# A change to a kernel

A Trainium2 kernel in raw Bass. Each change is traced through the code before it is run; then its result is given, and at the end why.

## The inputs

From the reference program:

~~~python
D_MODEL = 1024
BATCH = 1
SEQ = 1024
DEPTH = 2
DEC_BATCH = 8
DEC_SEQ = 1
PAST_LEN = 2048
PAGE_SIZE = 128
A_HEADS = 4
A_DK = 128
A_DV = 128
HGRN_CHUNK = 64
B_HEADS = 8
B_KV_HEADS = 2
B_GROUP = B_HEADS // B_KV_HEADS
B_HD = 64
L_CMP = 32
D_CMP = 16
CMP_HID = 64
L_SLC = 64
N_SEL = 16
WINDOW = 512
Q_BLOCK = 128
SEL_FORCE = 1e9
CONV_DIM = D_MODEL
CONV_W = 3
D_FF = 2816
EPS = 1e-6
N_A = (DEPTH + 1) // 2
N_C = DEPTH // 2
AB_MIX = A_HEADS * A_DV + B_HEADS * B_HD
KV_W = 2 * B_KV_HEADS * B_HD
AB_SPLIT = (A_HEADS * A_DK, A_HEADS * A_DK, A_HEADS * A_DV, A_HEADS * A_DV,
            B_HEADS * B_HD, KV_W, KV_W, KV_W, 3 * B_HEADS)
AB_IN = sum(AB_SPLIT)
kernel_name = 'hgrn2_nsa_shortconv_convffn_step'
_drawn_inputs = setup_inputs
def setup_inputs(seed: int = 0) -> dict:
    key = jax.random.key(seed)
    ks = iter(jax.random.split(key, 32))
    def nrm(shape, scale):
        return jax.random.normal(next(ks), shape, jnp.float32) * scale
    def gain(shape):
        return 1.0 + nrm(shape, 0.05)
    n_pages = PAST_LEN // PAGE_SIZE
    n_used = DEC_BATCH * n_pages
    n_pool = (5 * n_used + 3) // 4
    wb = min(WINDOW, PAST_LEN)
    page_table = jax.random.permutation(next(ks), n_pool)[:n_used].reshape(DEC_BATCH, n_pages).astype(jnp.int32)
    return {
        'x_prompt': nrm((BATCH, SEQ, D_MODEL), 1.0),
        'x_sample': nrm((DEC_BATCH, DEC_SEQ, D_MODEL), 1.0),
        'cache_cmp_kv': nrm((n_pool, PAGE_SIZE, N_A, 2, B_KV_HEADS, B_HD), 1.0),
        'cache_slc_kv': nrm((n_pool, PAGE_SIZE, N_A, 2, B_KV_HEADS, B_HD), 1.0),
        'state_win_kv': nrm((N_A, DEC_BATCH, wb, 2, B_KV_HEADS, B_HD), 1.0),
        'state_hgrn': nrm((N_A, DEC_BATCH, A_HEADS, A_DK, A_DV), 0.5),
        'state_sconv': nrm((N_C, DEC_BATCH, CONV_W - 1, CONV_DIM), 1.0),
        'state_ffn': nrm((DEPTH, DEC_BATCH, CONV_W - 1, 2 * D_FF), 1.0),
        'page_table': page_table,
        'norm_mix': gain((DEPTH, D_MODEL)),
        'norm_ffn': gain((DEPTH, D_MODEL)),
        'norm_final': gain((D_MODEL,)),
        'ab_w_in': nrm((N_A, D_MODEL, AB_IN), D_MODEL ** -0.5),
        'ab_w_out': nrm((N_A, AB_MIX, D_MODEL), AB_MIX ** -0.5),
        'hgrn_lb_logits': nrm((N_A + 1, A_HEADS * A_DK), 0.5),
        'hgrn_norm': gain((N_A, A_HEADS * A_DV)),
        'cmp_pe': nrm((N_A, 2, L_CMP, B_HD), 0.5),
        'cmp_w1': nrm((N_A, 2, L_CMP * B_HD, CMP_HID), (L_CMP * B_HD) ** -0.5),
        'cmp_w2': nrm((N_A, 2, CMP_HID, B_HD), CMP_HID ** -0.5),
        'c_w_in': nrm((N_C, D_MODEL, 3 * CONV_DIM), D_MODEL ** -0.5),
        'c_conv': nrm((N_C, CONV_W, CONV_DIM), CONV_W ** -0.5),
        'c_w_out': nrm((N_C, CONV_DIM, D_MODEL), CONV_DIM ** -0.5),
        'ffn_up': nrm((DEPTH, D_MODEL, 2 * D_FF), D_MODEL ** -0.5),
        'ffn_conv': nrm((DEPTH, CONV_W, 2 * D_FF), CONV_W ** -0.5),
        'ffn_down': nrm((DEPTH, D_FF, D_MODEL), D_FF ** -0.5),
    }
def setup_inputs(seed=0):
    import zlib
    import numpy as np
    out = dict(_drawn_inputs(seed))
    spreads = {}
    factors = {}
    for name, (base, spread) in spreads.items():
        noise = np.random.default_rng([zlib.crc32(name.encode()), seed]).standard_normal(out[name].shape)
        drawn = base * np.exp(spread * noise) if base else spread * noise
        out[name] = __import__('jax').numpy.asarray(drawn.astype(out[name].dtype))
    for name, factor in factors.items():
        out[name] = (out[name] * factor).astype(out[name].dtype)
    return out
~~~

## The kernel

This version passes the check below. Parts that the changes do not touch are left out, as marked.

~~~python
from contextlib import ExitStack, contextmanager
import numpy as np
import concourse.bass as bass
from concourse import mybir
F32 = mybir.dt.float32
F16 = mybir.dt.float16
I32 = mybir.dt.int32
ALU = mybir.AluOpType
ACT = mybir.ActivationFunctionType
AX_X = mybir.AxisListType.X
ds = bass.ds
P = 128
# ... lines 13 to 17 left out
NC = T // P
# ... lines 19 to 25 left out
HB, HD = 8, 64
PAST, PAGE = 2048, 128
NPG = PAST // PAGE
NPOOL = 160
WIN = 512
CMP, STRIDE = 32, 16
NCP = T // STRIDE - 1
NCS = PAST // STRIDE - 1
NBLK = PAST // 64 + 1
STEPS = STRIDE // 2
# ... lines 36 to 42 left out
class Chain:
    def __init__(self, engine, sem):
        self.engine, self.sem, self.base, self.k = engine, sem, 0, 0
    def up(self, instruction):
        instruction.then_inc(self.sem, 1)
        self.k += 1
    def settle(self):
        self.engine.wait_ge(self.sem, self.base + self.k)
    def link(self, instruction):
        self.up(instruction)
        self.settle()
    @contextmanager
    def turns(self, count, per):
        start = self.base + self.k
        with self.engine.Fori(0, count) as i:
            self.base, self.k = i * per + start, 0
            yield i
            assert self.k == per, f"the body raises {self.k} times, not {per}"
        self.base, self.k = start + count * per, 0
# ... lines 62 to 83 left out
def program(nc, x, wk8, wdn, small, cst, hmask, s_hgrn, wgate, pages, cmp_t, slc_kt, slc_v, win_kt, win_v, state_win,
            w1, w2, pe_t, csn, bias_w, bias_s, tri, table, table_c, s_ff, w_ff, s_sc, w_sc,
            o_y, o_hgrn_p, o_hgrn_s, o_cmp_p, o_slc_p, o_win_p, o_cmp_s, o_slc_s, o_win_s, o_sc, o_ff):
    with ExitStack() as ctx:
        def sb(name, shape, dt=F32):
            return ctx.enter_context(nc.sbuf_tensor(name, shape, dt))
        def sem(name):
            return ctx.enter_context(nc.semaphore(name))
# ... lines 92 to 99 left out
        pg = sb("pg", [1, NB * NPG], I32)
# ... lines 101 to 120 left out
        VH = reg(o + 10248, NC + 2, P)
        AM = reg(o + 11528, 2, (LEV + 1) * P)
        AT = reg(o + 13576, 2, P)
        KN = reg(o + 13832, 2, P)
        OT = reg(o + 14088, TT)
        S = reg(o + 15120, P)
        EE = reg(o + 15248, NC)
        VMs = reg(o + 11528, NB, P)[0:NB]
        WG = sb("WG", [P, KD, 3 * HB])
        HM = sb("HM", [P, LEV + 1, P])
        KVT = reg(8256, 4, TT)
        VSL, VWN = reg(12384, NC, P), reg(13408, NC, P)
        SNT = reg(14432, 6, P)
        GT = reg(15200, NC + 1, 3 * HB)
# ... lines 135 to 141 stand in the diff
        KCP, VCP = reg(28736, P), reg(29888, P)
        TMP = reg(30672, 512)[0:64]
        HID = [reg(n, 512)[0:64] for n in (31184, 14432)]
        W2 = reg(31696, 2, HD)[0:64]
        PB = reg(31824, 2)[0:64]
        PEX = reg(31828, 2, CMP)
        PBT = reg(31892, 2, 2)[0:64]
        QB = reg(30016, NB, NB * HB)
        KW = hT[:, :, :].rearrange("p a b -> p (a b)")[:, 0:NB * WIN].rearrange("p (b n) -> p b n", b=NB)
        VW = hT[:, :, :].rearrange("p a b -> p (a b)")[:, NB * WIN:2 * NB * WIN].rearrange(
            "p (b t n) -> p b t n", b=NB, t=WIN // P)
        KB = [reg(19520 + n * PAST, PAST) for n in range(2)]
        VB = [reg(23616 + n * PAST, NPG, P) for n in range(2)]
        TRI, TA, TB = (reg(23616 + n * 1089, NBLK, NBLK)[0:64] for n in range(3))
        SX, SB = reg(15416, PAST + 1)[0:64], reg(17465, PAST + 1)[0:64]
        PTS, PTW = reg(17465, NPG, 64), reg(27712, WIN // P, 64)
# ... lines 158 to 191 left out
        HN = reg(0, KD, TT)
# ... lines 193 to 210 left out
        exp_here = sem("exp_here")
        g_here = sem("g_here")
        sl_in = sem("sl_in")
        vm_here = sem("vm_here")
        sn_here = sem("sn_here")
        so_here = sem("so_here")
        at_here = sem("at_here")
        oc_here = sem("oc_here")
        s_here = sem("s_here")
        ot_here = sem("ot_here")
        ot_sq = sem("ot_sq")
        mix_here = sem("mix_here")
        sn_out = sem("sn_out")
        s_out = sem("s_out")
        half_used = sem("half_used")
        nat_out = sem("nat_out")
# ... lines 227 to 232 stand in the diff
        bias_in = sem("bias_in")
        tri_in = sem("tri_in")
        qb_zero = sem("qb_zero")
        qb_here = sem("qb_here")
        sx_max = sem("sx_max")
        sx_exp = sem("sx_exp")
        pc_here = sem("pc_here")
        kb_in = [sem(f"kb_in{n}") for n in range(2)]
        kb_sw = [sem(f"kb_sw{n}") for n in range(2)]
        kb_used = sem("kb_used")
        vb_in = [sem(f"vb_in{n}") for n in range(2)]
        vb_sw = [sem(f"vb_sw{n}") for n in range(2)]
        vb_used = sem("vb_used")
# ... lines 246 to 297 left out
        def wait_full(e, u, i=None, per=0):
            e.wait_ge(ps_full, at(i, per, u - 1))
        def wait_free(e, u, i=None, per=0):
            e.wait_ge(ps_free[u % 2], at(i, per // 2, u // 2))
        def wait_emptied(e, u, i=None, per=0):
            wait_free(e, u + 2, i, per)
# ... lines 304 to 316 left out
        def parts_unit(q):
            u = U_H + (q // 2) * HEAD_PS
            return U_C if q == NB else u + (17 if q % 2 else 6)
        def kv_unit(q):
            u = U_H + (q // 2) * HEAD_PS
            return U_C + 1 if q == NB else u + (19 if q % 2 else 9)
# ... lines 323 to 338 left out
        def spans(i):
            return ((1, slice((NC - 1 - i) * P, T)), (2, slice(T + (4 - min(i, 4)) * P, T + 640)),
                    (0, slice(T + 640, T + 640 + NCP)))
        def pages_of(engine, part, first, what, dst, signal, free):
            pages = [engine.value_load(pg[0:1, ds(first + n, 1)], min_val=0, max_val=NPOOL - 1) for n in part]
            free()
            for n, page in zip(part, pages):
                src = what[ds(page, 1)]
                src = src.rearrange("a p b -> p a b" if len(what.shape) == 3 else "a p k b -> p (a k) b")
                engine.dma_start(dst(n), src).then_inc(signal, 16)
        def key_page(engine, part, signals, i, b):
            pages_of(engine, part, i * (2 * NPG) + b * NPG, slc_kt,
                     lambda j: KB[b].unsqueeze(1)[:, :, j * P:(j + 1) * P], signals[b],
                     lambda: engine.wait_ge(kb_used, at(i, 2, b + 1)))
        def value_page(engine, part, signals, i, b):
            pages_of(engine, part, i * (2 * NPG) + b * NPG, slc_v, lambda j: VB[b][:, j:j + 1, :], signals[b],
                     lambda: engine.wait_ge(vb_used, at(i, 2, b + 1)))
        SP_PART, ACT_PART, POOL_PART = range(0, 5), range(5, 10), range(10, NPG)
        HW_PAGES = 16 * (len(SP_PART) + len(ACT_PART))
        SW_PAGES = 16 * len(POOL_PART)
        def samples(engine, load, part, signals, turns=(0, NB // 2)):
# ... lines 360 to 367 left out
        def split_high(act, c, i=None, per=0, width=D):
            n = c % 2
            act.wait_ge(w_in[n], at(i, 8 * per, 16 * ((W_M + c) // 2 + 1)))
            act.activation(W2H[:, n, 0, 0:width], W[:, n, 0:width], ACT.Copy, scale=UNIT).then_inc(wh_here, 1)
        def split_low(dve, c, i=None, per=0, width=D):
            n = c % 2
            dve.wait_ge(wh_here, at(i, per, c + 1))
            dve.scalar_tensor_tensor(W2H[:, n, 1, 0:width], W[:, n, 0:width], UNIT, W2H[:, n, 0, 0:width],
                                     ALU.mult, ALU.subtract).then_inc(w_split, 1)
        @block.sync
        def _(sp):
            for k in range(KD):
                sp.dma_start(xT[:, k, :], x[:, k, :]).then_inc(x_in[k], 16)
            sp.dma_start(cs[:, :, :], cst).then_inc(c_in, 16)
            sp.dma_start(sm[:, :], small).then_inc(c_in, 16)
            sp.dma_start(HM[:, :, :], hmask).then_inc(c_in, 16)
            sp.dma_start(WG[:, :, :], wgate).then_inc(c_in, 16)
            sp.dma_start(pg[:, :], pages).then_inc(c_in, 16)
# ... lines 386 to 402 stand in the diff
                    wait_full(sp, U_H + h * HEAD_PS + k)
                    sp.dma_start(W[:, w % 2, 0:D], wk8[w + 2]).then_inc(w_in[w % 2], 16)
                wait_full(sp, parts_unit(2 * h))
                pages_in(2 * h + 1)
                if h + 1 < HA:
                    wait_full(sp, parts_unit(2 * h + 1))
                    pages_in(2 * h + 2)
            for n in range(6):
                wait_full(sp, kv_tile[n])
                sp.dma_start(W[:, n % 2, 0:D], wk8[W_KV + n + 2]).then_inc(w_in[n % 2], 16)
            wait_full(sp, U_G)
            sp.wait_ge(mix_here, HA)
            sp.dma_start(CSN, csn).then_inc(vec_in, 16)
            sp.dma_start(BW, bias_w).then_inc(vec_in, 16)
# ... lines 417 to 431 left out
            def after_tiles(name, index, following):
                c, n = STEP[name], PLAN_N[name]
                with sp.Fori(0, n // 2 - 1) as i:
                    for k in range(2):
                        sp.wait_ge(w_split, at(i, 2, c + k + 1))
                        sp.dma_start(W[:, k, 0:D].unsqueeze(1),
                                     wk8[ds(i * 2 + (index + 2 + k), 1)].rearrange("a p n -> p a n")
# ... lines 439 to 442 left out
            def after_down(name, chunks, following):
                c = STEP[name]
                with sp.Fori(0, KD - 1) as i:
                    for k in range(2):
                        sp.wait_ge(w_split, at(i, 2, c + k + 1))
                        sp.dma_start(W[:, k, :].unsqueeze(1), chunks[ds(i * 2 + 2 + k, 1)].rearrange("a p n -> p a n")
# ... lines 449 to 485 left out
            sp.wait_ge(snat_out, 16 * 6)
            sp.wait_ge(win_copied, 16)
            sp.wait_ge(sn_out, 16 * 5)
            sp.wait_ge(s_out, 16 * 5)
        @block.gpsimd
        def _(pool):
            pool.memset(eps[:, 0:1], EPS).then_inc(ps_free[0], 1)
            pool.memset(eps[:, 1:2], 0.0).then_inc(ps_free[1], 1)
            pool.memset(eps[:, 2:3], 0.0).then_inc(acc_here, 2)
            pool.memset(eps[:, 3:4], 0.0).then_inc(sn_out, 16)
            pool.memset(eps[:, 4:5], 0.0).then_inc(s_out, 16)
            pool.memset(eps[:, 5:6], 0.0).then_inc(st_here, 2)
            pool.memset(eps[:, 6:7], 0.0).then_inc(z_here, 1)
            pool.memset(eps[:, 7:8], 0.0).then_inc(cy_here, 1)
            pool.memset(eps[:, 8:9], 0.0).then_inc(kb_used, 2)
            pool.memset(eps[:, 9:10], 0.0).then_inc(vb_used, 2)
            for h in range(HA):
                u = U_H + h * HEAD_PS
                pool.dma_start(SL, s_hgrn[:, ds(h, 1)].rearrange("b a k v -> k (b a) v")).then_inc(sl_in, 16)
                pool.wait_ge(f_here, h + 1)
                pool.tensor_tensor(KT, ones[:, 0:1].to_broadcast([P, TT]), FT, ALU.subtract).then_inc(k_here, 1)
                pool.wait_ge(k_here, h + 1)
                wait_emptied(pool, u + 1)
                for lev in range(LEV):
                    g = G[:, lev, :].rearrange("p (n t m) -> p n t m", t=2, m=1 << lev)
                    q = QT[:, 0:T].rearrange("p (n t m) -> p n t m", t=2, m=1 << lev)
                    k = KT[:, 0:T].rearrange("p (n t m) -> p n t m", t=2, m=1 << lev)
                    pool.wait_ge(exp_here, h * (LEV + 2) + lev + 2)
                    pool.tensor_tensor(g[:, :, 0, :], g[:, :, 0, :], k[:, :, 0, :], ALU.mult)
                    pool.tensor_tensor(g[:, :, 1, :], g[:, :, 1, :], q[:, :, 1, :], ALU.mult).then_inc(g_here, 1)
                pool.wait_ge(s_here, h * (NC + 1) + 1)
                pool.tensor_tensor(QE, QE, QT[:, 0:T], ALU.mult)
                pool.wait_ge(exp_here, (h + 1) * (LEV + 2))
                pool.tensor_tensor(KE, KE, KT[:, 0:T], ALU.mult).then_inc(g_here, 1)
                pool.wait_ge(sn_here, h + 1)
            pool.dma_start(o_win_s[:, 0:WIN - 1], state_win[:, 1:WIN]).then_inc(win_copied, 16)
            pool.wait_ge(c_in, 16 * 5)
            wait_full(pool, U_S - 1)
            pool.memset(QB, 0.0).then_inc(qb_zero, 1)
            samples(pool, key_page, POOL_PART, kb_sw)
            pool.wait_ge(rank_done, 1)
            samples(pool, value_page, POOL_PART, vb_sw)
            wait_full(pool, U_S + 7)
            for k in range(HA):
                pool.tensor_copy(H2[:, k, 0, :], mix[:, k, :]).then_inc(mix_hi, 1)
                pool.wait_ge(mix_hi, k + 1)
                pool.tensor_tensor(H2[:, k, 1, :], mix[:, k, :], H2[:, k, 0, :], ALU.subtract).then_inc(mix_a, 1)
            def ffn_rows(tiles, pairs):
                with pool.Fori(0, KF // 2) as i:
                    for p in range(2):
                        for n in range(2):
# ... lines 537 to 539 left out
                            o18 = FO[:, ds(t, 1), :]
# ... lines 541 to 543 left out
                            pool.tensor_copy(smp[:, :, :, 0], FS[:, ds(t, 1), 1, :]).then_inc(st_here, 1)
                        row = Z2[:, ds(i * 2 + p, 1), :, :]
# ... lines 546 to 556 left out
            with pool.Fori(0, KD // 2) as i:
                for n in range(2):
                    t = i * 2 + n
                    pool.wait_ge(u_here, at(i, 2, 2 * KF + n + 1))
                    o18 = CO[:, ds(t, 1), :]
# ... lines 562 to 564 left out
                    pool.tensor_copy(smp[:, :, :, 0], CSS[:, ds(t, 1), 1, :]).then_inc(st_here, 1)
                    row = Z2[:, ds(t, 1), :, :]
# ... lines 567 to 573 left out
        def _(act):
# ... lines 575 to 590 left out
            def parts_out(q):
                u = parts_unit(q)
                wait_full(act, u)
                if q:
                    wait_emptied(act, parts_unit(q - 1))
                hid = bank(u)[64:128]
                if q == 0:
                    act.activation(PBT.rearrange("p k r -> p (k r)"), hid[:, 1, 0:4], ACT.Copy)
                m = 512 if q < NB else 256
                act.activation(TMP[:, 0:m], hid[:, 0, 0:m], ACT.Copy).then_inc(tmp_here, 1)
            def hidden(q):
                cols = NCS if q < NB else NCP
                wait_emptied(act, parts_unit(q))
                h = HID[q % 2][:, 0:4 * cols].rearrange("p (k c) -> p k c", k=2)
                act.activation(h[:, 0, :], h[:, 0, :], ACT.Silu, bias=PB[:, 0:1])
                act.activation(h[:, 1, :], h[:, 1, :], ACT.Silu, bias=PB[:, 1:2]).then_inc(hid_here, 1)
            def compressed(q):
                cols = NCS if q < NB else NCP
                u = kv_unit(q)
                wait_full(act, u)
                kv = bank(u)
# ... lines 612 to 623 stand in the diff
                act.activation(QE, AL[:, 0:T], ACT.Exp).then_inc(exp_here, 1)
                for lev in range(LEV):
                    act.wait_ge(diff_here, h * (LEV + 1) + lev + 1)
                    act.activation(G[:, lev, :], G[:, lev, :], ACT.Exp).then_inc(exp_here, 1)
                act.wait_ge(diff_here, (h + 1) * (LEV + 1))
                act.activation(KE, KE, ACT.Exp).then_inc(exp_here, 1)
                wait_full(act, u + 2)
                act.activation(three(VT), wide(u + 2), ACT.Copy).then_inc(ps_free[u % 2], 1)
                wait_full(act, u + 3)
                act.activation(three(mix[:, ds(h, 1), :].rearrange("p a n -> p (a n)")), wide(u + 3), ACT.Sigmoid
                               ).then_inc(ps_free[(u + 1) % 2], 1)
                wait_full(act, u + 4)
                act.activation(three(mix[:, ds(h + HA, 1), :].rearrange("p a n -> p (a n)")), wide(u + 4), ACT.Copy,
                               scale=HD ** -0.5).then_inc(ps_free[u % 2], 1)
                wait_full(act, u + 5)
                v = bank(u + 5)
                for n in range(2):
                    act.activation(VH[:, 4 * n:4 * n + 4, :], v[:, n, :].rearrange("p (a b) -> p a b", b=P), ACT.Copy)
                act.activation(VH[0:NB, NC:NC + 2, :], v[0:NB, 2, 0:2 * P].rearrange("p (a b) -> p a b", b=P),
                               ACT.Copy).then_inc(ps_free[(u + 1) % 2], 1)
                parts_out(2 * h)
                hidden(2 * h)
                act.wait_ge(sn_here, h + 1)
                act.dma_start(o_hgrn_s[:, ds(h, 1)].rearrange("b a k v -> k (b a) v"), SN).then_inc(sn_out, 16)
                compressed(2 * h)
# ... lines 649 to 654 stand in the diff
                act.wait_ge(ot_here, (h + 1) * NC)
                act.activation(G[:, 0, 0:T], OT[:, 0:T], ACT.Square)
                act.activation(G[:, 1, 0:NB], OT[:, T:TT], ACT.Square).then_inc(ot_sq, 1)
                parts_out(2 * h + 1)
                wait_full(act, u + 18)
                act.activation(G[:, 2, :], bank(u + 18)[:, 0:2, :].rearrange("p a b -> p (a b)"), ACT.Sqrt,
                               bias=eps[:, 0:1])
                act.activation(G[:, 3, 0:NB], bank(u + 18)[:, 2, 0:NB], ACT.Sqrt,
                               bias=eps[:, 0:1]).then_inc(ps_free[(u + 18) % 2], 1)
                hidden(2 * h + 1)
                compressed(2 * h + 1)
            act.wait_ge(sn_out, 16 * (HA + 1))
            kv_out = (o_cmp_p[:, 0], o_cmp_p[:, 1], o_slc_p[:, 0], o_slc_p[:, 1], o_win_p[:, 0], o_win_p[:, 1])
            kv_out_s = (o_cmp_s[:, 0], o_cmp_s[:, 1], o_slc_s[:, 0], o_slc_s[:, 1], o_win_s[:, WIN - 1, 0],
# ... lines 669 to 672 left out
            def hold(n):
                wait_full(act, kv_tile[n])
                act.activation(three(held[n]), wide(kv_tile[n]), ACT.Copy).then_inc(ps_free[kv_tile[n] % 2], 1)
            def turn(n):
                u = kv_turn[n]
                wait_full(act, u)
                act.activation(turned[n], bank(u)[:, 0:2, :].rearrange("p a b -> p (a b)"), ACT.Copy)
                act.activation(SNT[0:NB, n, :], bank(u)[0:NB, 2, 0:P], ACT.Copy).then_inc(ps_free[u % 2], 1)
                wait_emptied(act, u)
                rows = turned[n].rearrange("p (c d) -> p c d", d=P)
                if n >= 4:
                    rows = rows[:, NC - WIN // P:]
                act.dma_start(kv_out[n].rearrange("(c p) d -> p c d", p=P), rows).then_inc(nat_out, 16)
                act.dma_start(kv_out_s[n], SNT[0:NB, n, :]).then_inc(snat_out, 16)
            hold(0)
            act.wait_ge(mix_here, HA)
            for n in range(1, 6):
                hold(n)
# ... lines 691 to 719 left out
            def heads_out(pair):
                i, j = pair // HA, pair % HA
                act.wait_ge(pv_full, 2 * pair + 2)
                act.activation(mix[:, HA + j, i * P:(i + 1) * P], PS[:, 6, 0:P], ACT.Copy).then_inc(pv_free, 1)
            def second(n, i, j, half):
                if half == 0 and n:
                    heads_out(n // 2 - 1)
                for g in range(groups[i]):
                    m = len(blocks(i)[4 * g:4 * g + 4])
                    act.wait_ge(t_full, group_at[n] + g + 1)
                    act.activation(PT[:, half, 4 * g * P:(4 * g + m) * P],
                                   PS[:, TURN_BANKS[(group_at[n] + g) % 3], 0:m * P], ACT.Copy).then_inc(t_free, 1)
# ... lines 732 to 737 left out
            for k in range(HA, 2 * HA):
                act.activation(H2[:, k, 0, :], mix[:, k, :], ACT.Copy).then_inc(mix_hb, 1)
            def squares(k, n, norm, i):
                act.wait_ge(acc_here, at(i, 2, KD * norm + n + 1))
                act.activation(SQ[n].unsqueeze(1), xT[:, ds(k, 1), :], ACT.Square).then_inc(sq_here, 1)
            def after_norm(norm):
                u = PLAN[f"norm{norm}"][0]
                roots(norm, u)
                if norm < 4:
                    for k in range(KD):
                        act.wait_ge(t_here, KD * (norm - 1) + k + 1)
                        act.activation(H2[:, k, 0, :], HN[:, k, :], ACT.Copy).then_inc(hi_here, 1)
# ... lines 750 to 775 left out
            def ffn_up(name, tiles, pairs):
                u, c = PLAN[name][0], STEP[name]
                def turn(i, widths):
                    for p in range(2):
                        for n in range(2):
# ... lines 781 to 786 left out
                            act.activation(three(U[n][:, 2:2 + TT]), wide(t), ACT.Copy, scale=1 / UNIT).then_inc(u_here, 1)
                            act.activation(three(Y[n]), wide(t), ACT.Copy, scale=FWD[:, ds(i * 4 + k, 1)]
# ... lines 789 to 792 left out
                        act.activation(Z2[:, ds(i * 2 + p, 1), 0, :], Y[0].unsqueeze(1), ACT.Copy).then_inc(zhi_here, 1)
# ... lines 794 to 796 left out
            def last_tap(n, sent):
                act.wait_ge(up_in, 16 * sent)
                act.activation(FWD, FW[:, :, 2], ACT.Copy, scale=1 / UNIT).then_inc(fwd_here, 1)
# ... lines 800 to 805 left out
            with act.Fori(0, KD // 2) as i:
                for n in range(2):
# ... lines 808 to 811 left out
                    act.activation(three(Y[0]), wide(v), ACT.Copy, scale=1 / UNIT).then_inc(ps_free[v % 2], 1)
# ... lines 813 to 817 left out
                    act.activation(Z2[:, ds(i * 2 + n, 1), 0, :], Y[1].unsqueeze(1), ACT.Copy).then_inc(cy_hi, 1)
# ... lines 819 to 823 left out
        def _(dve):
            own = Chain(dve, dve_done)
            def one_over(norm, u):
                for m in range(TN):
# ... lines 828 to 831 left out
                    own.up(dve.reciprocal(three(RS)[:, m, :], three(RS)[:, m, :]))
                own.settle()
            dve.memset(ACC, 0.0).then_inc(dve_done, 1)
            own.k += 1
            dve.wait_ge(c_in, 16 * 5)
            lg = sm[:, NORMS * KD:NORMS * KD + 8].rearrange("p (a h) -> p a h", a=2)
            own.link(dve.tensor_tensor(lb[:, 0, :], lg[:, 0, :], lg[:, 1, :], ALU.max))
# ... lines 839 to 841 left out
            own.link(dve.tensor_tensor(lb[:, 0, :], lb[:, 1, :], lb[:, 2, :], ALU.add))
            own.link(dve.reciprocal(lb[:, 0, :], lb[:, 0, :]))
            own.link(dve.tensor_tensor(lb[:, 3, :], lb[:, 1, :], lb[:, 0, :], ALU.mult))
            own.link(dve.tensor_scalar(lb[:, 4, :], lb[:, 3, :], -1.0, 1.0, ALU.mult, ALU.add))
# ... lines 846 to 853 left out
            def parts_sum(q):
                u = parts_unit(q)
                hid = bank(u)[0:64]
                dve.wait_ge(tmp_here, q + 1)
                if q >= 2:
                    wait_full(dve, kv_unit(q - 2))
# ... lines 860 to 863 left out
                dve.tensor_tensor(
                    HID[q % 2][:, 0:4 * n].rearrange("p (a n) -> p a n", a=4),
                    hid[:, 0, 0:m].rearrange("p (a n) -> p a n", a=4)[:, :, 0:n],
                    TMP[:, 0:m].rearrange("p (a n) -> p a n", a=4)[:, :, 1:n + 1], ALU.add).then_inc(ps_free[u % 2], 1)
            for h in range(HA):
                u = U_H + h * HEAD_PS
                wait_emptied(dve, u)
                dve.tensor_scalar(FT, FT, lb[:, 4, ds(h, 1)], lb[:, 3, ds(h, 1)], ALU.mult, ALU.add
# ... lines 872 to 932 left out
                own.link(dve.reciprocal(G[:, 3, 0:NB], G[:, 3, 0:NB]))
                gain = sm[:, ds(h + (NORMS * KD + 8), 1)]
                own.up(dve.scalar_tensor_tensor(OT[:, 0:T], OT[:, 0:T], gain, G[:, 2, :], ALU.mult, ALU.mult))
                own.link(dve.scalar_tensor_tensor(OT[:, T:TT], OT[:, T:TT], gain, G[:, 3, 0:NB], ALU.mult, ALU.mult))
                m = mix[:, ds(h, 1), :].rearrange("p a n -> p (a n)")
                dve.tensor_tensor(m, m, OT, ALU.mult).then_inc(mix_here, 1)
            def pairs(k):
                wait_emptied(dve, kv_tile[k])
                dve.tensor_copy(XP[0:64, k, 0:T], KVT[0:64, k, 0:T])
                dve.tensor_copy(XP[64:128, k, 0:T - STEPS], KVT[0:64, k, STEPS:T])
                dve.tensor_copy(XP[0:64, k, T:2 * T], KVT[64:128, k, 0:T])
                dve.tensor_copy(XP[64:128, k, T:2 * T - STEPS], KVT[64:128, k, STEPS:T]).then_inc(xp_here, 1)
# ... lines 945 to 951 left out
            for half in range(2):
                rows = slice(64 * half, 64 * half + 64)
                for j in range(HA):
                    ins = dve.tensor_copy(qf[rows, j + 4 * half:j + 4 * half + 72 * (NB - 1) + 1:72],
                                          mix[rows, HA + j, T:TT])
# ... lines 957 to 962 left out
            own.link(dve.tensor_reduce(GS, G24.rearrange("p (h c) -> p c h", c=3), AX_X, ALU.add))
# ... lines 964 to 973 left out
            own.link(dve.reciprocal(RI[:, 0:1], DS[:, 0:1]))
# ... lines 975 to 980 left out
            own.link(dve.reciprocal(RI[:, 2:3], DS[:, 2:3]))
# ... lines 982 to 987 left out
            own.link(dve.memset(SCO[:, 0:1], 1e9))
            own.link(dve.memset(SCO[:, NBLK - 2:NBLK], 1e9))
# ... lines 990 to 992 left out
            own.up(dve.tensor_tensor(TA, other, mine, ALU.is_gt))
            own.link(dve.tensor_tensor(TB, other, mine, ALU.is_equal))
            own.link(dve.tensor_tensor(TB, TB, TRI, ALU.mult))
            own.link(dve.tensor_tensor(TA, TA, TB, ALU.add))
            own.link(dve.tensor_reduce(RANK, TA, AX_X, ALU.add))
# ... lines 998 to 1000 left out
            sb3 = SB[:, 0:PAST].rearrange("p (b n) -> p b n", n=64)
            own.link(dve.tensor_tensor(sb3, sb3, SELB[:, 0:NBLK - 1].unsqueeze(2).to_broadcast([64, NBLK - 1, 64]), ALU.add))
# ... lines 1003 to 1007 left out
            dve.tensor_tensor(SX[:, PAST:PAST + 1], d[0:64, 2, 0:1], SB[:, PAST:PAST + 1], ALU.add)
            dve.tensor_tensor(SX[:, 0:1024], d[0:64, 0:2, :].rearrange(flat), SB[:, 0:1024], ALU.add
                              ).then_inc(ps_free[U_S % 2], 1)
            dve.tensor_tensor(SX[:, 1024:PAST], e[0:64, 0:2, :].rearrange(flat), SB[:, 1024:PAST], ALU.add
# ... lines 1012 to 1016 left out
            own.link(dve.reciprocal(RI[:, 1:2], DS[:, 1:2]))
            own.link(dve.tensor_scalar(SX, SX, RI[:, 1:2], GS[:, 1:2], ALU.mult, ALU.mult))
            dve.wait_ge(sw_here, 1)
            own.up(dve.tensor_scalar(T8[:, 0, :], B8, SX[:, PAST:PAST + 1], None, ALU.mult))
# ... lines 1021 to 1026 left out
            for part, src in ((0, PS[:, 6, 0:128]), (1, bank(U_S + 7)[:, 0, 0:192])):
                own.up(dve.tensor_reduce(OB2[:, part, :], src.rearrange("p (a c) -> p c a", c=64), AX_X, ALU.add))
            own.settle()
            own.link(dve.tensor_tensor(OB, OB2[:, 0, :], OB2[:, 1, :], ALU.add))
# ... lines 1031 to 1034 left out
            own.k += 1
# ... lines 1036 to 1073 left out
            for n in range(2):
                own.up(dve.memset(U[n][:, 0:2], 0.0))
            own.settle()
# ... lines 1077 to 1082 left out
            def add_tile(u, k, n, norm, i):
                wait_full(dve, u + n, i, 2)
                t = xT[:, ds(k, 1), :].rearrange("p a (n m) -> p (a n) m", n=TN)
# ... lines 1086 to 1089 left out
            def normed(norm):
                one_over(norm, PLAN[f"norm{norm}"][0])
                for k in range(KD):
                    to = HN if norm < 4 else hT
                    dve.scalar_tensor_tensor(to[:, k, :], xT[:, k, :], sm[:, norm * KD + k:norm * KD + k + 1], RS,
# ... lines 1095 to 1099 left out
            def residual(name, norm):
                u, c = PLAN[name][0], STEP[name]
                own.link(dve.memset(ACC, 0.0))
# ... lines 1103 to 1107 left out
            def down_residual(name, norm, last=False):
                u, c = PLAN[name][0], STEP[name]
                own.link(dve.memset(ACC, 0.0))
# ... lines 1111 to 1120 left out
            def taps(y, row, old, weight, last=None):
                own.up(dve.scalar_tensor_tensor(y[:, 0:T], row[:, 1:1 + T], weight(1), y[:, 0:T], ALU.mult, ALU.add))
                own.link(dve.scalar_tensor_tensor(y[:, T:TT], old(1), weight(1), y[:, T:TT], ALU.mult, ALU.add))
                own.up(dve.scalar_tensor_tensor(y[:, 0:T], row[:, 0:T], weight(0), y[:, 0:T], ALU.mult, ALU.add))
                ins = dve.scalar_tensor_tensor(y[:, T:TT], old(0), weight(0), y[:, T:TT], ALU.mult, ALU.add)
                if last is None:
                    own.link(ins)
                else:
                    ins.then_inc(last, 1)
            def ffn_up(name, tiles, pairs):
                u, c = PLAN[name][0], STEP[name]
                def turn(i, widths):
                    for p in range(2):
                        for n in range(2):
# ... lines 1135 to 1138 left out
                            taps(Y[n], U[n], lambda r: FS[:, ds(i * 4 + t, 1), r, :].rearrange("p a b -> p (a b)"),
                                 lambda r: FW[:, ds(i * 4 + t, 1), r], None if n else y_here)
                        dve.wait_ge(silu_here, at(i, 2, pairs + p + 1))
                        dve.tensor_tensor(Y[0], Y[0], Y[1], ALU.mult).then_inc(zm_here, 1)
                with own.turns(KF // 2 - 1, 14) as i:
# ... lines 1144 to 1152 left out
            with own.turns(KD // 2, 8) as i:
                for n in range(2):
# ... lines 1155 to 1165 left out
                    dve.tensor_scalar(Y[1], U[n][:, 2:2 + TT], CSW[:, ds(t, 1), 2], None, ALU.mult
                                      ).then_inc(ps_free[(v + 1) % 2], 1)
                    wait_emptied(dve, v + 1, i, 6)
                    taps(Y[1], U[n], lambda r: CSS[:, ds(t, 1), r, :].rearrange("p a b -> p (a b)"),
                         lambda r: CSW[:, ds(t, 1), r])
# ... lines 1171 to 1180 left out
        def _(pe):
# ... lines 1182 to 1186 left out
                    pe.matmul(wide(u)[:, m, :], mean_d, ACC[:, m * TW:(m + 1) * TW], start=True, stop=True
                              ).then_inc(ms_here if m < TN - 1 else ps_full, 1)
            def tile(u, w, src, i=None, up=0, wp=0, ready=0):
                wait_free(pe, u, i, up)
                pe.wait_ge(w_in[w % 2], at(i, 8 * wp, 16 * (w // 2 + 1)))
                for k in range(KD):
                    if ready:
                        pe.wait_ge(h_here, ready + k)
                    for m in range(TN):
                        ins = pe.matmul(wide(u)[:, m, :], W[:, w % 2, k * P:(k + 1) * P],
                                        src[:, k, m * TW:(m + 1) * TW], start=(k == 0), stop=(k == KD - 1))
                ins.then_inc(ps_full, 1)
            def parts(q):
                u = parts_unit(q)
# ... lines 1201 to 1212 stand in the diff
                                      start=(n == 0), stop=(n == STEPS - 1))
                cols = 256 if q < NB else 128
                for k in range(2):
                    for n in range(STEPS):
                        ins = pe.matmul(ps[:, 0, cols * k:cols * k + cols], W1[:, k, n, :],
                                        x[:, k, n] if q < NB else XP[:, k, n:n + STRIDE * 127 + 1:STRIDE],
                                        start=(n == 0), stop=(n == STEPS - 1))
                ins.then_inc(ps_full, 1)
            def kv(q):
                u, cols = kv_unit(q), NCS if q < NB else NCP
                wait_free(pe, u)
                pe.wait_ge(hid_here, q + 1)
                ps = bank(u)
                h = HID[q % 2][:, 0:4 * cols].rearrange("p (k h n) -> p k h n", k=2, h=2)
# ... lines 1227 to 1232 left out
            for h in range(HA):
# ... lines 1234 to 1252 left out
                def att(c):
# ... lines 1254 to 1256 left out
                    tok = slice(c * P, (c + 1) * P)
# ... lines 1258 to 1270 left out
                for c in range(NC):
# ... lines 1272 to 1274 left out
                    tok = slice(c * P, (c + 1) * P)
# ... lines 1276 to 1307 left out
            for c in range(NC + 1):
                tok = slice(c * P, min((c + 1) * P, TT))
# ... lines 1310 to 1374 left out
            for t in range(NPG):
# ... lines 1376 to 1384 left out
            for b in range(NB):
                pe.wait_ge(vb_in[b % 2], HW_PAGES * (b // 2 + 1))
                pe.wait_ge(vb_sw[b % 2], SW_PAGES * (b // 2 + 1))
                for t in range(NPG):
                    ins = pe.matmul(ps[:, 0, b * 8:b * 8 + 8], VB[b % 2][:, t, :], PTS[:, t, b * 8:b * 8 + 8],
                                    start=(t == 0), stop=(t == NPG - 1))
# ... lines 1391 to 1393 left out
            def first(n, i, j, half):
                rows = slice(64 * half, 64 * half + 64)
                q = mix[rows, HA + j, i * P:(i + 1) * P]
# ... lines 1397 to 1400 left out
                for cols, key, src in (slc, 0, 2), (win, max(0, i - 4) * P, 3):
                    lo = cols.start
                    while lo < cols.stop:
                        end = min(cols.stop, (lo // 512 + 1) * 512)
                        pe.matmul(psf[:, lo:end], q, KVT[rows, src, key:key + end - lo], start=True, stop=True)
                        lo, key = end, key + end - lo
                pe.matmul(psf[:, cmp], q, KCP[rows, 0:NCP], start=True, stop=True).then_inc(sc_full, 1)
            def second(n, i, j, half):
                bl = blocks(i)
                rows = slice(64 * half, 64 * half + 64)
                def values(g):
# ... lines 1412 to 1414 left out
                    for b, (kind, t, _) in enumerate(bl[4 * g:4 * g + 4]):
                        p = PT[:, half, (4 * g + b) * P:(4 * g + b + 1) * P]
                        if kind == "cmp":
                            v, p = VCP[0:NCP, rows], p[0:NCP]
                        else:
                            v = (VSL if kind == "slc" else VWN)[:, t, rows]
                        ins = pe.matmul(PS[rows, 6, 0:P], v, p, start=(g == b == 0),
# ... lines 1422 to 1449 left out
            def stage(name, src, ready):
# ... lines 1451 to 1475 left out
            stage("mix_out", H2, lambda f: pe.wait_ge(*((mix_a, f + 1) if f < HA else (mix_b, f - HA + 1))))
            norm(PLAN["norm1"][0], 1)
            stage("up0", H2, normed(1))
            down("down0", 0)
            norm(PLAN["norm2"][0], 2)
            stage("conv_in", H2, normed(2))
            stage("conv_out", Z2, lambda f: pe.wait_ge(cy_here, f + 2))
            norm(PLAN["norm3"][0], 3)
            stage("up1", H2, normed(3))
            down("down1", KF)
            norm(PLAN["norm4"][0], 4)
def kernel(**inputs):
    import concourse.bacc as bacc
    from concourse.bass_utils import run_bass_kernel_spmd as run
    a = {k: np.asarray(v) for k, v in inputs.items()}
    r = np.arange
    def columns(w, cols):
        k = w.shape[0] // P
        return w[:, cols].reshape(k, P, len(cols)).transpose(1, 0, 2).reshape(P, -1)
    def feature(v):
        v = v.reshape(v.shape[:-1] + (-1, P))
        return np.moveaxis(v, (-1, -2), (0, 1))
    ab, ab_out = a["ab_w_in"][0], a["ab_w_out"][0]
    pair = [np.concatenate([j * HD + r(HD), (j + HA) * HD + r(HD)]) for j in range(HA)]
# ... lines 1500 to 1503 left out
    mixed = np.concatenate([r(HA * P)] + [HA * P + p for p in pair])
    chunks += [columns(ab_out[mixed], n * P + r(P)) for n in range(KD)]
    hidden = np.stack([r(KF), KF + r(KF)], 1).reshape(-1)
    up = [[columns(a["ffn_up"][n], t * P + r(P)) for t in hidden] for n in range(2)]
    three = np.stack([r(KD), KD + r(KD), 2 * KD + r(KD)], 1).reshape(-1)
    chunks += up[0] + [columns(a["c_w_in"][0], t * P + r(P)) for t in three]
    chunks += [columns(a["c_w_out"][0], t * P + r(P)) for t in range(KD)] + up[1]
    down = [[columns(a["ffn_down"][n][h * KH * P:(h + 1) * KH * P], t * P + r(P)) for t in range(KD) for h in range(2)]
            for n in range(2)]
    x = np.concatenate([a["x_prompt"][0], a["x_sample"][:, 0]])
    small = np.concatenate([feature(v) for v in (
        a["norm_mix"][0], a["norm_ffn"][0], a["norm_mix"][1], a["norm_ffn"][1], a["norm_final"],
        a["hgrn_lb_logits"][0], a["hgrn_lb_logits"][1], a["hgrn_norm"][0])], 1)
    s, t = np.meshgrid(r(P), r(P), indexing="ij")
    cst = np.zeros((P, 4, P), np.float32)
    cst[:, 0], cst[:, 1], cst[:, 2], cst[:, 3] = np.eye(P), 1 / D, 1 / P, 1
    hmask = np.zeros((P, LEV + 1, P), np.float32)
    hmask[:, 0] = np.eye(P)
# ... lines 1522 to 1526 left out
    csn = np.zeros((P, 330), np.float32)
    csn[0:64, 0:64] = row[:, None] // HA == row[None] // HA
    start, block = r(NCS)[:, None] * STRIDE, r(NBLK)[None] * 64
    csn[0:NCS, 64:97] = (start < block + 64) & (start + CMP > block)
    by_row = slope[row % HB][:, None]
    csn[0:64, 97:97 + NCS] = -by_row * (PAST - (start[:, 0] + CMP - 1))[None]
    csn[0:64, 224:232] = row[:, None] // HB == r(NB)[None]
    csn[0:NB, 232:296] = row[None] // HB == r(NB)[:, None]
    csn[0:64, 296:320] = row[:, None] % HB == r(3 * HB)[None] // 3
    csn[:, 320:328] = -slope
    csn[:, 328] = r(P) >= CMP - 1
    bias_w = (-by_row * (WIN - r(WIN + 1))[None]).astype(np.float32)
    bias_w[:, 0] = -FAR
    bias_s = (-by_row * (PAST - r(PAST + 1))[None]).astype(np.float32)
    tri = np.broadcast_to((r(NBLK)[None] < r(NBLK)[:, None]).astype(np.float32), (64, NBLK, NBLK))
    far = lambda dist, keep: np.where(keep, dist, FAR).astype(np.float32)
    dist = r(P)[:, None] - (r(T) - (T - P))[None]
    dist_w = r(P)[:, None] - (r(640) - 512)[None]
    table = np.concatenate([far(dist, dist >= 0), far(dist_w, (dist_w >= 0) & (dist_w < WIN))], 1)
    dist_c = (r(NC) * P)[None, :, None] + r(P)[:, None, None] - (r(64) * STRIDE + CMP - 1)[None, None]
# ... lines 1547 to 1568 stand in the diff
        "s_sc": rows_t(a["state_sconv"][0]), "w_sc": feature(a["c_conv"][0]),
    }
    made = {
        "o_y": (P, KD, TT), "o_hgrn_p": (HA, P, P), "o_hgrn_s": (NB, HA, P, P), "o_cmp_p": (T, 2, P), "o_slc_p": (T, 2, P),
        "o_win_p": (WIN, 2, P), "o_cmp_s": (NB, 2, P), "o_slc_s": (NB, 2, P), "o_win_s": (NB, WIN, 2, P),
        "o_sc": (P, KD, 2 * (NB + 1)), "o_ff": (2, P, 2 * KF, 2 * (NB + 1)),
    }
    nc = bacc.Bacc("TRN2", target_bir_lowering=False, num_devices=1)
    arrays = {n: np.ascontiguousarray(v) for n, v in given.items()}
    args = [nc.dram_tensor(n, v.shape, mybir.dt.from_np(v.dtype), kind="ExternalInput").ap() for n, v in arrays.items()]
    args += [nc.dram_tensor(n, v, F32, kind="ExternalOutput").ap() for n, v in made.items()]
    program(nc, *args)
    o = run(nc, [arrays], core_ids=[0]).results[0]
    y = o["o_y"].transpose(2, 1, 0).reshape(TT, D)
    def last_rows(v, order=None):
        if order is not None:
            back = np.empty_like(v)
            back[:, order] = v
            v = back
        v = v.transpose(2, 1, 0).reshape(2 * (NB + 1), -1)
        return v[:2][None], v[2:].reshape(NB, 2, -1)
    sc_p, sc_s = last_rows(o["o_sc"])
    ff = [last_rows(o["o_ff"][n], hidden) for n in range(2)]
    kv = (2, 2, HD)
    return (
        y[:T][None], y[T:][:, None],
        o["o_cmp_p"].reshape(1, T, 1, *kv), o["o_slc_p"].reshape(1, T, 1, *kv), o["o_win_p"].reshape(1, 1, WIN, *kv),
        o["o_hgrn_p"][None, None], sc_p[None], np.stack([f[0] for f in ff]),
        o["o_cmp_s"].reshape(NB, 1, 1, *kv), o["o_slc_s"].reshape(NB, 1, 1, *kv), o["o_win_s"].reshape(1, NB, WIN, *kv),
        o["o_hgrn_s"][None], sc_s[None], np.stack([f[1] for f in ff]),
    )
~~~

## The check

Each version is built for the chip and then run in the instruction-level simulator with its race detector on. The run must end, and the outputs must be finite and agree with the reference within bounds. A version can fail by a data race, a semaphore race, a deadlock, NaN or inf, wrong values, a read of memory that it has not written, or a refusal by the build. The simulator fills memory that was never written with NaN and refuses most reads of bytes that still belong to an earlier tile.

## Change 1, to the kernel above

~~~diff
--- before.py
+++ after.py
@@ -135,7 +135,8 @@
         NAT = reg(15416, 4, T)
         VX = reg(27712, TT)
         xf = xT[:, :, :].rearrange("p a b -> p (a b)")
-        XC = xf[:, 0:2 * PAST].rearrange("p (j c) -> p j c", j=NPG)
+        XC = xf[:, 0:2 * PAST].rearrange("p (j k c) -> p j k c", j=NPG, k=2)
+        XS = xf[:, 0:2 * PAST].rearrange("p (r i s) -> p r i s", i=2, s=STEPS)
         XP = xf[:, 0:2 * XPW].rearrange("p (k n) -> p k n", k=2)
         W1 = xf[:, 4160:6208].rearrange("p (k n m) -> p k n m", k=2, n=STEPS)
         KC, VC = (xf[:, n:n + NB * P].rearrange("p (b n) -> p b n", b=NB) for n in (6208, 7232))
@@ -227,6 +228,7 @@
         snat_out = sem("snat_out")
         w1_in = sem("w1_in")
         xc_in = sem("xc_in")
+        sides_here = sem("sides_here")
         pb_here = sem("pb_here")
         vec_in = sem("vec_in")
         win_in = sem("win_in")
@@ -386,17 +388,22 @@
             for w in range(2):
                 sp.dma_start(W[:, w, 0:D], wk8[w]).then_inc(w_in[w], 16)
             sp.dma_start(W2, w2).then_inc(w1_in, 16)
-            sp.dma_start(PEX, pe_t).then_inc(w1_in, 16)
+            sp.dma_start(PEX[0:64], pe_t).then_inc(w1_in, 16)
+            sp.dma_start(PEX[64:128, :, 0:CMP - STEPS], pe_t[:, :, STEPS:CMP]).then_inc(w1_in, 16)
             def pages_in(q):
                 with sp.Fori(0, NPG // 4) as j:
                     for n in range(4):
                         page = sp.value_load(pg[0:1, ds(j * 4 + (q * NPG + n), 1)], min_val=0, max_val=NPOOL - 1)
-                        sp.dma_start(XC[:, ds(j * 4 + n, 1), :], cmp_t[ds(page, 1)].rearrange("a p k b -> p (a k) b")
-                                     ).then_inc(xc_in, 16)
+                        sp.dma_start(XC[:, ds(j * 4 + n, 1)].rearrange("p j k c -> p (j k) c"),
+                                     cmp_t[ds(page, 1)].rearrange("a p k b -> p (a k) b")).then_inc(xc_in, 16)
             sp.wait_ge(h_here, KD)
             sp.wait_ge(c_in, 16 * 5)
             pages_in(0)
-            sp.dma_start(W1, w1).then_inc(w1_in, 16)
+            w1s = w1.rearrange("d (k r i s) m -> d k r i s m", k=2, r=2, i=2)
+            for n in range(2):
+                for k in range(2):
+                    for r in range(2):
+                        sp.dma_start(W1[64 * n:64 * n + 64, k, :, 64 * r:64 * r + 64], w1s[:, k, r, n]).then_inc(w1_in, 16)
             for h in range(HA):
                 for k in range(HEAD_TILES):
                     w = W_H + h * HEAD_TILES + k
@@ -612,12 +619,31 @@
                 act.activation(KC[:, q, 0:cols] if q < NB else KCP[:, 0:cols], kv[:, 0, 0:cols], ACT.Copy)
                 act.activation(VC[0:cols, q, :] if q < NB else VCP[0:cols], kv[0:cols, 1, 0:P], ACT.Copy
                                ).then_inc(ps_free[u % 2], 1)
+            own = Chain(act, sides_here)
+            def sides(q, step):
+                n, stage = step // 3, step % 3
+                hold = [v.rearrange("p (r s) -> p r s", s=STEPS) for v in (HID[q % 2], TMP)]
+                if step == 0:
+                    if q >= 2:
+                        wait_full(act, kv_unit(q - 2))
+                    if q:
+                        wait_emptied(act, parts_unit(q - 1))
+                    act.wait_ge(xc_in, 16 * NPG * (q + 1))
+                else:
+                    own.settle()
+                for m in range(2):
+                    rows = slice(64 * (2 * n + m), 64 * (2 * n + m) + 64)
+                    lower, upper = XS[0:64, rows, 1], XS[64:128, rows, 0]
+                    to, source = ((hold[m], upper), (upper, lower), (lower, hold[m]))[stage]
+                    own.up(act.activation(to, source, ACT.Copy))
             for h in range(HA):
                 u = U_H + h * HEAD_PS
                 wait_full(act, u)
                 act.activation(three(FT), wide(u), ACT.Sigmoid).then_inc(ps_free[u % 2], 1)
                 act.wait_ge(f_here, h + 1)
                 act.activation(AL, FT, ACT.Ln).then_inc(la_here, 1)
+                for n in range(6):
+                    sides(2 * h, n)
                 wait_full(act, u + 1)
                 act.activation(three(QT), wide(u + 1), ACT.Copy).then_inc(ps_free[(u + 1) % 2], 1)
                 act.wait_ge(a_here, (h + 1) * NC)
@@ -649,6 +675,8 @@
                 for c in range(NC):
                     act.wait_ge(oc_here, h * NC + c + 1)
                     act.activation(OT[:, c * P:(c + 1) * P], PS[:, 6, 0:P], ACT.Copy).then_inc(ot_here, 1)
+                    if 2 <= c:
+                        sides(2 * h + 1, c - 2)
                 act.wait_ge(s_here, (h + 1) * (NC + 1))
                 act.dma_start(o_hgrn_p[ds(h, 1)].rearrange("a k v -> k a v"), S.unsqueeze(1)).then_inc(s_out, 16)
                 wait_emptied(act, att_unit(u, NC - 1))
@@ -1201,12 +1229,12 @@
                 wait_free(pe, u)
                 ps = bank(u)
                 if q < NB:
-                    pe.wait_ge(xc_in, 16 * NPG * (q + 1))
-                    x = XC.rearrange("p j (k h n s) -> p k s h j n", k=2, h=2, s=STEPS)
+                    pe.wait_ge(sides_here, 12 * (q + 1))
+                    x = XC.rearrange("p j k (n h s) -> p k s h j n", h=2, s=STEPS)
                 else:
                     pe.wait_ge(xp_here, 2)
                 if q == 0:
-                    pe.wait_ge(w1_in, 16 * 3)
+                    pe.wait_ge(w1_in, 16 * 11)
                     for k in range(2):
                         for n in range(STEPS):
                             pe.matmul(ps[:, 1, 2 * k:2 * k + 2], W1[:, k, n, :], PEX[:, k, n:n + STRIDE + 1:STRIDE],
@@ -1547,22 +1575,17 @@
     table_c = far(dist_c, dist_c >= 0)
     def rows_t(v):
         return feature(v).transpose(0, 1, 3, 2)
-    w1 = a["cmp_w1"][0].reshape(2, 2, 2, STEPS, HD, 64).transpose(2, 4, 0, 3, 1, 5).reshape(P, 2, STEPS, P)
-    pe_t = np.zeros((2, HD, 2, CMP), np.float32)
-    pe_t[0] = a["cmp_pe"][0].transpose(2, 0, 1)
-    pe_t[1, :, :, 0:CMP - STEPS] = pe_t[0, :, :, STEPS:]
+    w1 = a["cmp_w1"][0].reshape(2, CMP, HD, 64).transpose(2, 0, 1, 3).reshape(HD, 2 * CMP, 64)
     win = a["state_win_kv"][0].reshape(NB, WIN, 2, P)
     cmp_pool, slc_pool = (a[n].reshape(NPOOL, PAGE, 2, P) for n in ("cache_cmp_kv", "cache_slc_kv"))
     given = {
         "x": feature(x).transpose(0, 1, 2), "wk8": np.stack(chunks), "wdn": np.stack([np.stack(d) for d in down]),
         "small": small, "cst": cst, "hmask": hmask, "s_hgrn": a["state_hgrn"][0],
         "wgate": columns(ab, 3328 + r(24)).reshape(P, KD, 24), "pages": a["page_table"].reshape(1, -1),
-        "cmp_t": cmp_pool.reshape(NPOOL, PAGE // STRIDE, 2, STEPS, 2, 2, HD).transpose(0, 2, 6, 4, 5, 1, 3).reshape(
-            NPOOL, P, 1, 4 * HD),
-        "slc_kt": slc_pool[:, :, 0].transpose(0, 2, 1), "slc_v": slc_pool[:, :, 1],
+        "cmp_t": cmp_pool.transpose(0, 3, 2, 1), "slc_kt": slc_pool[:, :, 0].transpose(0, 2, 1), "slc_v": slc_pool[:, :, 1],
         "win_kt": win[:, :, 0].transpose(2, 0, 1),
         "win_v": win[:, :, 1].reshape(NB, WIN // P, P, P).transpose(2, 0, 1, 3), "state_win": win,
-        "w1": w1, "w2": a["cmp_w2"][0].transpose(1, 0, 2), "pe_t": pe_t.reshape(P, 2, CMP),
+        "w1": w1, "w2": a["cmp_w2"][0].transpose(1, 0, 2), "pe_t": a["cmp_pe"][0].transpose(2, 0, 1),
         "csn": csn, "bias_w": bias_w, "bias_s": bias_s, "tri": tri, "table": table, "table_c": table_c,
         "s_ff": np.stack([rows_t(a["state_ffn"][n])[:, hidden] for n in range(2)]),
         "w_ff": np.stack([feature(a["ffn_conv"][n])[:, hidden] for n in range(2)]),
~~~

### Trace

1. Hunks in order.
 - `XC` becomes `[P, 16, 2, 128]`. `XS` views the same 4096 columns of `xf` as `(r i s)` = 256 x 2 x 8.
 - New semaphore `sides_here`.
 - SP: `PEX` is loaded by two DMAs, each page by a `(j k)` view, and `W1` by eight DMAs.
 - ACT: new `Chain` and `sides(q, step)`, using `HID[q % 2]`, `TMP` and `XS`.
 - ACT calls `sides(2h, 0..5)` after the `Ln`, and `sides(2h+1, c-2)` in the chunk loop.
 - PE: waits on `sides_here` in place of `xc_in`, reads `x` with a new column order, and waits for `w1_in` at 176.
 - Host: `w1`, `pe_t` and `cmp_t` are only transposed.

2. Does the new page layout give PE the old operand? The old page had partition (i, hd) and columns (k, h, n, s), where a position is n*16 + i*8 + s. The new `cmp_pool.transpose(0, 3, 2, 1)` gives partition (h, hd) and columns k, then position (n, i, s). `sides` exchanges `XS[0:64, rows, 1]` (head 0, i=1) with `XS[64:128, rows, 0]` (head 1, i=0). Afterwards the lower half holds head 0, i=0 in slot 0 and head 1, i=0 in slot 1. The upper half holds head 0, i=1 and head 1, i=1. So partition is (i, hd) and slot is h, which is what `"p j k (n h s) -> p k s h j n"` names. Operand size stays 2*16*8 = 256 columns.

3. Do the rows cover everything? Step 0 has n=0, rows 0..63 and 64..127; step 3 has n=1, rows 128..191 and 192..255. r counts 16*2*8 = 256. Each piece is 64 x 8 = 512 elements, equal to `HID` and `TMP`. In the chunk loop c=2..7 gives steps 0..5. Covered exactly.

4. Is the three-way exchange ordered on ACT? Step 0 issues hold <- upper for m=0 and m=1, raising `sides_here` to 2. Step 1 settles at 2, then upper <- lower (4). Step 2 settles at 4, then lower <- hold (6). Step 3 settles at 6 before rewriting hold, so the hold reads have finished. The last step reaches 12. The increments sit on the activations, and the Trainium skill's PSUM page says that engine-attached updates fire on completion. For q=1 the count runs 12 to 24, for q=7 it ends at 96; PE waits for `12 * (q + 1)`, the full set each time.

5. Can step 0 of a later q overwrite live holds? `HID[q % 2]` was last read by the `kv(q-2)` matmuls; `wait_full(act, kv_unit(q - 2))` covers that. `TMP` was last read by DVE in `parts_sum(q-1)`, whose last instruction increments `ps_free`; `wait_emptied(act, parts_unit(q - 1))` covers it. Step 5 of q-1 also read `TMP`, but PE's parts(q-1) waited for it before DVE could finish. Later, `parts_out(q)` rewrites `TMP` only after `wait_full` of a unit that itself waited for all twelve activations, and DVE writes `HID` only after `tmp_here`.

6. `HID[1]` is `reg(14432, 512)` and is now written at c=2, earlier than before, while HGRN buffers are live. Does it overlap one? The value of `o` is left out. Printed spans after `o` end at `EE`, o+15256; with `TMP` at 30672, o=15416 abuts it exactly. Before that, four TT buffers from 8256 plus two 1024-wide buffers end at 14432 exactly, leaving 14432..15416 free. No printed line contradicts this, but it is an inference; no overlap is shown.

7. Could ACT wait for ever? For h=0 `pages_in(0)` is issued after `h_here` and `c_in`, neither dependent on `sides`. For q=1, SP issues pages after `wait_full(parts_unit(0))`; ACT reaches c=2 after `parts_out(0)`, so that unit is already full. For q=2, SP needs parts(1) full; ACT calls `sides(2, 0)` after `parts_out(1)`, `hidden(1)` and `compressed(1)`. The same holds for q=7. The other two waits in step 0 were already met by `hidden` and `compressed`. While ACT waits for pages, DMA progress does not need ACT, so no cycle forms.

8. Is XC reloaded over live data? `pages_in(q+1)` follows `wait_full(sp, parts_unit(q))`. Those matmuls waited for all twelve side copies and are the last readers. ACT's `wait_ge(xc_in, 256 * (q + 1))` asks for the complete count of that batch, and no later batch can have started. PE without its own `xc_in` wait is ordered through ACT. `XP` is written in the same columns only after the heads.

9. `W1`: source row (k, r, i, s) goes to partitions 64i.., column (k, s, 64r..). The old transpose (2, 4, 0, 3, 1, 5) is i, HD, k, s, r, m: identical. Slices are 64 x 8 x 64 on both sides. Writes occupy 4160..6208, outside XC. Count: `W2` 1, `PEX` 2, `W1` 8, total 11; 16*11 = 176 is the full sum.

10. `PEX[64:128, :, 24:32]` used to be zero and is now never written. Does PE read it? The slice `n:n + STRIDE + 1:STRIDE` names columns n and n+16; n=0 gives 0, 16 and n=7 gives 7, 23. Column 23 is the last, and the DMA fills 0..23. The gap is never read.

11. Operand rules: ACT copies partitions 64..127 to 0..63 already in `parts_out`, and the reverse starts at 64 with 64 lanes. Each access keeps partitions in dim 0. The view `(a k)` merges a size-1 `a` with k=2; whether a builder minds the stride of `a` is not printed, but size 1 makes the address unambiguous. Destination `(j k)` has strides 256 and 128, which merge. `hold` inside `sides` is a local name and does not replace the later function.

12. The copies are fp32 to fp32, so no rounding is added. The riskiest access is the early write of `HID[1]` and `TMP` as holding space; `wait_full(act, kv_unit(q - 2))` and `wait_emptied(act, parts_unit(q - 1))` close their printed users. The remaining doubt is the left-out layout line and the merged view. The forecast is that the version passes.

Verdict before the run: it passes the check (chance of passing: 85 in 100).

### Result

The version passed the check. It also gave the right result on a Trainium2 chip.

## Why change 1 passed

A near version failed with a data race:

~~~text
RaceCondition: Serialization hazard (Pool instruction with Q7 core 4 reading SBUF partitions 64-79 then Pool instruction with Q7 core 0 reading SBUF partitions 64-79): the earlier instruction is Pool instruction #45 and engine Pool is only synchronized with Pool instructions through #29 when the current instruction issues; two Q7 cores both reading, or both writing, the same 16 SBUF partitions at the same time can corrupt data and hang the Pool engine (seen on trn2 hardware). Make the Pool engine wait for the earlier instruction's completion before it issues the current one.
Earlier instruction:
[cut]
~~~

From that version to this one (the hunks that bear on the fault; 2 others are left out):

~~~diff
--- before.py
+++ after.py
@@ -508,28 +507,4 @@
             pool.memset(eps[:, 8:9], 0.0).then_inc(kb_used, 2)
             pool.memset(eps[:, 9:10], 0.0).then_inc(vb_used, 2)
-            own = Chain(pool, side_own)
-            def sides(q):
-                if q >= 2:
-                    wait_full(pool, kv_unit(q - 2))
-                if q:
-                    wait_emptied(pool, parts_unit(q - 1))
-                pool.wait_ge(xc_in, 16 * NPG * (q + 1))
-                hold = [v.rearrange("p (r s) -> p r s", s=STEPS) for v in (HID[q % 2], TMP)]
-                for n in range(2):
-                    rows = [slice(64 * (2 * n + m), 64 * (2 * n + m) + 64) for m in range(2)]
-                    for m in range(2):
-                        own.up(pool.tensor_copy(hold[m], XS[64:128, rows[m], 0]))
-                    own.settle()
-                    for m in range(2):
-                        own.up(pool.tensor_copy(XS[64:128, rows[m], 0], XS[0:64, rows[m], 1]))
-                    own.settle()
-                    for m in range(2):
-                        ins = pool.tensor_copy(XS[0:64, rows[m], 1], hold[m])
-                        if n == 0:
-                            own.up(ins)
-                    if n == 0:
-                        own.settle()
-                ins.then_inc(sides_here, 1)
-            sides(0)
             for h in range(HA):
                 u = U_H + h * HEAD_PS
@@ -552,5 +525,4 @@
                 pool.wait_ge(exp_here, (h + 1) * (LEV + 2))
                 pool.tensor_tensor(KE, KE, KT[:, 0:T], ALU.mult).then_inc(g_here, 1)
-                sides(2 * h + 1)
                 pool.wait_ge(sn_here, h + 1)
             pool.dma_start(o_win_s[:, 0:WIN - 1], state_win[:, 1:WIN]).then_inc(win_copied, 16)
@@ -648,4 +620,21 @@
                 act.activation(VC[0:cols, q, :] if q < NB else VCP[0:cols], kv[0:cols, 1, 0:P], ACT.Copy
                                ).then_inc(ps_free[u % 2], 1)
+            own = Chain(act, sides_here)
+            def sides(q, step):
+                n, stage = step // 3, step % 3
+                hold = [v.rearrange("p (r s) -> p r s", s=STEPS) for v in (HID[q % 2], TMP)]
+                if step == 0:
+                    if q >= 2:
+                        wait_full(act, kv_unit(q - 2))
+                    if q:
+                        wait_emptied(act, parts_unit(q - 1))
+                    act.wait_ge(xc_in, 16 * NPG * (q + 1))
+                else:
+                    own.settle()
+                for m in range(2):
+                    rows = slice(64 * (2 * n + m), 64 * (2 * n + m) + 64)
+                    lower, upper = XS[0:64, rows, 1], XS[64:128, rows, 0]
+                    to, source = ((hold[m], upper), (upper, lower), (lower, hold[m]))[stage]
+                    own.up(act.activation(to, source, ACT.Copy))
             for h in range(HA):
                 u = U_H + h * HEAD_PS
@@ -654,4 +643,6 @@
                 act.wait_ge(f_here, h + 1)
                 act.activation(AL, FT, ACT.Ln).then_inc(la_here, 1)
+                for n in range(6):
+                    sides(2 * h, n)
                 wait_full(act, u + 1)
                 act.activation(three(QT), wide(u + 1), ACT.Copy).then_inc(ps_free[(u + 1) % 2], 1)
@@ -685,4 +676,6 @@
                     act.wait_ge(oc_here, h * NC + c + 1)
                     act.activation(OT[:, c * P:(c + 1) * P], PS[:, 6, 0:P], ACT.Copy).then_inc(ot_here, 1)
+                    if 2 <= c:
+                        sides(2 * h + 1, c - 2)
                 act.wait_ge(s_here, (h + 1) * (NC + 1))
                 act.dma_start(o_hgrn_p[ds(h, 1)].rearrange("a k v -> k a v"), S.unsqueeze(1)).then_inc(s_out, 16)
@@ -1237,5 +1230,5 @@
                 ps = bank(u)
                 if q < NB:
-                    pe.wait_ge(sides_here, q + 1)
+                    pe.wait_ge(sides_here, 12 * (q + 1))
                     x = XC.rearrange("p j k (n h s) -> p k s h j n", h=2, s=STEPS)
                 else:
~~~

The easiest break is the in-place exchange between partitions 0-63 and 64-127. Each later stage overwrites what the previous one must have finished reading. `sides` puts `own.settle()` before steps 1 to 5, and every copy raises `sides_here` on the activation itself. The counts run 2, 4, up to 12 per q, and `pe.wait_ge(sides_here, 12 * (q + 1))` asks for all of them.

The near version ran the exchange on Pool. Its message states the deciding rule: two Q7 cores may not both read the same 16 partitions unless Pool waits for the earlier instruction. An operand starting at 0 gives core 4 partitions 64-79; `XS[64:128, rows[m], 0]` gives them to core 0.

The message does not print the pair. Likely it is `pool.tensor_tensor(KE, KE, KT[:, 0:T], ALU.mult)` and the first copy of `sides(2 * h + 1)`. From the `KT` subtraction, covered by `k_here`, to that multiply are 14 level products and 2 more, if LEV is 7 as the `AM` and `AT` offsets imply. That matches #29 to #45. The waits opening `sides` did not cover the multiply. Moving the copies to ACT leaves no Pool operand starting at 64 there, while the multiply stays. The GPSIMD page agrees that consecutive Pool instructions are no barrier between cores.

The trace in hindsight. The forecast was right. Step 4 decided it, with steps 5 and 8 closing reuse of the holds and of `XC`. Step 6 is false in "leaving 14432..15416 free": `SNT = reg(14432, 6, P)` takes 14432 to 15200 and `GT = reg(15200, NC + 1, 3 * HB)` takes 15200 to 15416, so `HID[1]` lies inside `SNT`. The printed `SNT` writes, in `turn`, come after the head loop. Step 6 also rested on an inferred `o`, and step 11 left open the view merging `(a k)`; the pass settles both doubts for this build, and the correct chip result agrees.

To carry over. When copies between partition halves are placed on an engine, check each stage's completion wait. On Pool, also check whether an unfinished neighbour whose operand starts at another partition gives the same 16 partitions to a different Q7 core.
